# A change to a kernel

A Trainium2 kernel in raw Bass. Each change is traced through the code before it is run; then its result is given, and at the end why.

## The inputs

From the reference program:

~~~python
D_MODEL = 1024
BATCH = 1
SEQ = 512
DEPTH = 2
HEAD_DIM = 64
A_HEADS = 8
A_KV_HEADS = 2
B_HEADS = 8
B_KV_HEADS = 2
IDX_HEADS = 8
IDX_DIM = 64
WINDOW = 128
BLOCK = 128
TOPK_MAX = 256
ROPE_THETA = 10000.0
D_FF = ((-(-8 * D_MODEL // 3)) + 255) // 256 * 256
ALPHA = (2.0 * DEPTH) ** 0.25
BETA = (8.0 * DEPTH) ** -0.25
A_Q = A_HEADS * HEAD_DIM
A_KV = A_KV_HEADS * HEAD_DIM
B_Q = B_HEADS * HEAD_DIM
B_KV = B_KV_HEADS * HEAD_DIM
I_Q = IDX_HEADS * IDX_DIM
I_K = IDX_DIM
I_W = IDX_HEADS
_PIECES = [A_Q, A_KV, A_KV, B_Q, B_KV, B_KV, I_Q, I_K]
SPLITS = [int(v) for v in np.cumsum(_PIECES)]
D_IN = SPLITS[-1] + I_W
kernel_name = "hybrid_swa_sink_dsa_deepnorm_adaln"
_drawn_inputs = setup_inputs
def setup_inputs(seed: int = 0) -> dict:
    key = jax.random.key(seed)
    ks = jax.random.split(key, 20)
    f32 = jnp.float32
    nrm = lambda k, shape, s: jax.random.normal(k, shape, f32) * s
    x = nrm(ks[0], (BATCH, SEQ, D_MODEL), 1.0)
    c = nrm(ks[1], (BATCH, D_MODEL), 1.0)
    offset = jax.random.randint(ks[2], (BATCH, 1), 0, 1024, dtype=jnp.int32)
    positions = offset + jnp.arange(SEQ, dtype=jnp.int32)[None, :]
    w_ada = nrm(ks[3], (DEPTH, D_MODEL, 6 * D_MODEL), 0.5 * D_MODEL ** -0.5)
    b_ada = nrm(ks[4], (DEPTH, 6 * D_MODEL), 0.01)
    col_scale = np.ones((D_IN,), np.float32)
    col_scale[SPLITS[1]:SPLITS[2]] = BETA
    col_scale[SPLITS[4]:SPLITS[5]] = BETA
    w_in = nrm(ks[5], (DEPTH, D_MODEL, D_IN), D_MODEL ** -0.5) * jnp.asarray(col_scale)
    attn_sinks = nrm(ks[6], (DEPTH, A_HEADS), 1.0)
    g_a = 1.0 + nrm(ks[7], (DEPTH, A_Q), 0.02)
    g_b = 1.0 + nrm(ks[8], (DEPTH, B_Q), 0.02)
    w_o = nrm(ks[9], (DEPTH, A_Q + B_Q, D_MODEL), BETA * (A_Q + B_Q) ** -0.5)
    ln1_g = 1.0 + nrm(ks[10], (DEPTH, D_MODEL), 0.02)
    ln1_b = nrm(ks[11], (DEPTH, D_MODEL), 0.02)
    w_gate = nrm(ks[12], (DEPTH, D_MODEL, D_FF), D_MODEL ** -0.5)
    w_up = nrm(ks[13], (DEPTH, D_MODEL, D_FF), D_MODEL ** -0.5)
    w_down = nrm(ks[14], (DEPTH, D_FF, D_MODEL), BETA * D_FF ** -0.5)
    ln2_g = 1.0 + nrm(ks[15], (DEPTH, D_MODEL), 0.02)
    ln2_b = nrm(ks[16], (DEPTH, D_MODEL), 0.02)
    return {"x": x, "c": c, "positions": positions, "w_ada": w_ada, "b_ada": b_ada,
            "w_in": w_in, "attn_sinks": attn_sinks, "g_a": g_a, "g_b": g_b, "w_o": w_o,
            "ln1_g": ln1_g, "ln1_b": ln1_b, "w_gate": w_gate, "w_up": w_up, "w_down": w_down,
            "ln2_g": ln2_g, "ln2_b": ln2_b}
def setup_inputs(seed=0):
    import zlib
    import numpy as np
    out = dict(_drawn_inputs(seed))
    spreads = {}
    factors = {'attn_sinks': 4.013, 'g_a': 6.032, 'g_b': 5.72}
    for name, (base, spread) in spreads.items():
        noise = np.random.default_rng([zlib.crc32(name.encode()), seed]).standard_normal(out[name].shape)
        drawn = base * np.exp(spread * noise) if base else spread * noise
        out[name] = __import__('jax').numpy.asarray(drawn.astype(out[name].dtype))
    for name, factor in factors.items():
        out[name] = (out[name] * factor).astype(out[name].dtype)
    return out
~~~

## The kernel

This version passes the check below. Parts that the changes do not touch are left out, as marked.

~~~python
from contextlib import ExitStack
import numpy as np
import concourse.bass as bass
from concourse import mybir
F32 = mybir.dt.float32
F32R = mybir.dt.float32r
I32 = mybir.dt.int32
ALU = mybir.AluOpType
ACT = mybir.ActivationFunctionType
P = 128
D_MODEL, SEQ, DEPTH = 1024, 512, 2
HD = 64
HEADS = 8
# ... lines 14 to 21 left out
KD = D_MODEL // P
# ... lines 23 to 25 left out
PW = 1024
# ... lines 27 to 34 left out
RING = 4
# ... lines 36 to 45 left out
SC_AT = (None, 0, 256, 640)
SC_W = 1152
P_RING = 4
QB_BANK = 5
QB_FREE = 40
PAIRS_FROM = 48
PT_RING = 4
DVE_HEADS = (3, 7)
LAG_T, LAG_V = 3, 5
LAG_NORM, LAG_ROOT, LAG_SCALE, LAG_Y, LAG_SPLIT = 6, 7, 8, 11, 12
QB_FRONT = 3
# ... lines 57 to 64 stand in the diff
AFFINE_AT = (4, 8, 18, 28)
EARLY_ROUNDS = 2
INDEX_ROUNDS = 3
ROUNDS_AT = {1: [5 * n // 2 for n in range(TOPK // 8 - EARLY_ROUNDS)],
             2: [8, 12, 16, 19, 24, 26, 29] + [39, 41, 43, 46, 48, 50, 52],
             3: [1 + 13 * n // 4 for n in range(TOPK // 8 - EARLY_ROUNDS - INDEX_ROUNDS)]}
ROUND_TILES = {i: [t for t in IDX_TILES if i in ROUNDS_AT[t]] for i in range(64)}
MASKS_AT = {36: (1,), 41: (3,), 54: (2,)}
SH1, SC1, SH2, SC2, GT1, GT2 = range(6)
ADA_ORDER = ((0, SH1), (0, SC1), (0, SH2), (0, GT1), (0, SC2), (1, SH1), (1, SC1), (1, SH2), (1, SC2),
             (0, GT2), (1, GT1), (1, GT2))
# ... lines 76 to 86 left out
def build_trunk(nc, x, c_col, positions, inv_freq, weights, w_ada, b_ada, b_gate, ln_col, ln_row, sinks, g_col, out):
    with ExitStack() as ctx:
        def sb(name, shape, dt=F32, on=ctx):
            return on.enter_context(nc.sbuf_tensor(name, shape, dt))
        def sem(name):
            return ctx.enter_context(nc.semaphore(name))
        bank = [ctx.enter_context(nc.psum_tensor(f"bank{i}", [P, 512], F32)) for i in range(8)]
# ... lines 94 to 100 left out
        ada_w = sb("ada_w", [P, RING, PW])
        ada_acc = sb("ada_acc", [P, 2, PW])
        gt_row = sb("gt_row", [P, D_MODEL])
        g_row = sb("g_row", [P, D_MODEL])
        b_row = sb("b_row", [P, D_MODEL])
        ident = sb("ident", [P, P])
        ones = sb("ones", [P, P])
# ... lines 108 to 110 left out
        cc = sb("cc", [P, 2, KD])
# ... lines 112 to 128 left out
        exp_first = sb("exp_first", [P, 1])
        sb("ahead_of_shared", [P, 32])
        with ExitStack() as att:
            pq = sb("pq", [P, 2, T, 512], on=att)
            pk = sb("pk", [P, T, 256], on=att)
            v_b = sb("v_b", [P, T, P + HD], on=att)
            v_a = sb("v_a", [P, T, P + HD], on=att)
            wi = sb("wi", [P, T, HEADS], on=att)
            qT = sb("qT", [P, 2, PAIRS, SEQ], on=att)
            kiT = sb("kiT", [P, SEQ], on=att)
            kT = sb("kT", [P, 2, KV_HEADS, SEQ], on=att)
# ... lines 140 to 145 stand in the diff
        keys = kT[:].rearrange("p a b s -> p (a b s)")
        first_ada = [ada_w[:, n, :] for n in range(RING)]
        first_ada += [queries[:, n * PW:(n + 1) * PW] for n in range(4)]
        first_ada += [keys[:, n * PW:(n + 1) * PW] for n in range(2)]
        first_ada += [pT[:, 2 * n:2 * n + 2, :].rearrange("p a s -> p (a s)") for n in range(2)]
        first_ada += [pq[:, 0, 2 * n:2 * n + 2, :].rearrange("p a s -> p (a s)") for n in range(2)]
        first_ada += [pk[:].rearrange("p t n -> p (t n)"), g_row[:]]
        with ExitStack() as ffn:
            gu_hi = sb("gu_hi", [P, FG[0], SEQ], F32R, on=ffn)
            gu_lo = sb("gu_lo", [P, FG[0], SEQ], F32R, on=ffn)
            silu_g = sb("silu_g", [P, 2, SEQ], on=ffn)
# ... lines 157 to 160 left out
        ada_in = [sem(f"ada_in{i}") for i in range(RING)]
# ... lines 162 to 181 left out
        keys_zeroed = sem("keys_zeroed")
        y_normed = sem("y_normed")
        y_squared = sem("y_squared")
        roped = sem("roped")
# ... lines 186 to 190 left out
        tables_ready = sem("tables_ready")
# ... lines 192 to 208 left out
        y_ready = sem("y_ready")
        y_transposed = sem("y_transposed")
        yT_hi = sem("yT_hi")
        yT_lo = sem("yT_lo")
        z_done = sem("z_done")
        xhat_ready = sem("xhat_ready")
        affine_done = sem("affine_done")
        gate_read = sem("gate_read")
        gu_ready = sem("gu_ready")
        gu_hi_ready = sem("gu_hi_ready")
        gu_lo_ready = sem("gu_lo_ready")
# ... lines 220 to 225 stand in the diff
        gate_in = [sem("gate_in0"), sem("gate_in1")]
        gt_spread = sem("gt_spread")
        gt_taken = sem("gt_taken")
        dve_step = sem("dve_step")
        rope_angle = sem("rope_angle")
        rope_table = sem("rope_table")
# ... lines 232 to 237 stand in the diff
            return g % 2 if g < 5 else int(g not in (9, 11))
        def converted(l, p):
            return l * NP + p + 1
        def used(l, p):
            return RING + l * NP + p + 1
        def gained(p):
            l, j = p // NP, (p % NP - WO_P) % 4
            return [(slice(kk * 512, (kk + 1) * 512), gcol[:, l, j // 2, (2 * j + kk) % 4:(2 * j + kk) % 4 + 1])
                    for kk in range(2)]
        def slot(l, p):
            return (l * NP + p) % RING
        def place(q, t):
            return WO0_ORDER.index(t) if q == WO0 else t
# ... lines 251 to 303 left out
        def rope_views(c, t):
            heads = (8, 4, 8, 2, 8)[c]
            v = pk[:, t, 0:heads * HD] if c in (1, 3) else pq[:, (c // 2) % 2, t, :]
# ... lines 307 to 309 left out
        def rotate(engine, c, t, src=None):
# ... lines 311 to 318 left out
        def rotate_sum(engine, c, t):
            _, (v, a, b) = rope_views(c, t)
            return engine.tensor_tensor(v, a, b, ALU.add)
# ... lines 322 to 341 left out
                    sp.dma_start(w_raw[:, s, :], weights[i * RING + s]).then_inc(raw_in[s], 16)
            for t in range(T):
                for half in range(2):
                    sp.wait_ge(out_ready, 2 * t + half + 1)
                    cols = slice(half * HALF, (half + 1) * HALF)
                    sp.dma_start(out[t][:, cols], xs[:, t, cols]).then_inc(out_done, 16)
            sp.wait_ge(out_done, 16 * 2 * T)
        @block.gpsimd
        def _(pool):
            fetched = [2 * KD]
# ... lines 352 to 358 stand in the diff
                    fetched[0] += 1
            def rsqrt(l, r):
                n = rs_index(l, r)
                pool.wait_ge(rs_asked, n + 1)
                nc.gpsimd.tensor_tensor(rs_out[:, n:n + 1], rs_in[:, n:n + 1], minus_half[:], ALU.pow)\
                    .then_inc(rs_done, 1)
            def rope(l, c, t):
                pool.wait_ge(proj_evac, at_evac(l, c, t))
                if c == 0 and t == 0:
                    pool.wait_ge(h_lo, at_tile(2 * l, T - 1))
# ... lines 369 to 391 left out
            def affine(stage, t):
                pool.wait_ge(row_in, 32 * stage)
                pool.wait_ge(x_transposed, at_tile(stage, t))
                for half in range(2):
                    cols = slice(half * HALF, (half + 1) * HALF)
                    m = nc.gpsimd.tensor_tensor(xs[:, t, cols], xs[:, t, cols], g_row[:, cols], ALU.mult)
                m.then_inc(affine_scaled, 1)
                pool.wait_ge(affine_scaled, t + 1)
                for half in range(2):
                    cols = slice(half * HALF, (half + 1) * HALF)
                    m = nc.gpsimd.tensor_tensor(xs[:, t, cols], xs[:, t, cols], b_row[:, cols], ALU.add)
                m.then_inc(affine_done, 1)
            def ln_rows(stage):
                if stage > 1:
                    pool.wait_ge(affine_done, at_tile(stage - 2, T - 1))
                pool.dma_start(g_row[:], ln_row[stage - 1, 0:1, :].to_broadcast([P, D_MODEL])).then_inc(row_in, 16)
                pool.dma_start(b_row[:], ln_row[stage - 1, 1:2, :].to_broadcast([P, D_MODEL])).then_inc(row_in, 16)
# ... lines 409 to 411 left out
            nc.gpsimd.memset(ones[:], 1.0).then_inc(consts, 1)
            pool.wait_ge(pool_step, 3)
            nc.gpsimd.affine_select(out=ident[:], in_=ident[:], compare_op=ALU.not_equal, fill=1.0, base=0,
                                    pattern=[[-1, P]], channel_multiplier=1).then_inc(consts, 1)
            nc.gpsimd.affine_select(out=band[:, 0:P], in_=band[:, 0:P], compare_op=ALU.is_ge, fill=NEG, base=-1,
                                    pattern=[[1, P]], channel_multiplier=-1).then_inc(consts, 1)
            nc.gpsimd.affine_select(out=band[:, P:2 * P], in_=band[:, P:2 * P], compare_op=ALU.is_ge, fill=NEG,
                                    base=0, pattern=[[-1, P]], channel_multiplier=1).then_inc(consts, 1)
            summed = 0
            for g in range(2):
                first, total = SUM_FIRST[g][:2]
                for i, n in enumerate(SUM_FIRST[g][1:]):
                    pool.wait_ge(ada_scaled, 4 * g + i + 2)
                    if i > 0:
                        pool.wait_ge(ada_summed, summed)
                    nc.gpsimd.tensor_tensor(first_ada[total], first_ada[total], first_ada[n if i else first], ALU.add)\
                        .then_inc(ada_summed, 1)
                    summed += 1
            for l in range(DEPTH):
                if l == 0:
# ... lines 432 to 438 stand in the diff
                pool.wait_ge(roped, at_roped(l, 0, T - 1))
                for g in range(KV_HEADS):
                    other = slice((1 - g) * HD, (2 - g) * HD)
                    nc.gpsimd.memset(kT[other, :, g, :], 0.0).then_inc(keys_zeroed, 1)
                    pool.wait_ge(keys_zeroed, 2 * l + g + 1)
# ... lines 444 to 457 stand in the diff
                        pool.wait_ge(roped, at_roped(l, 4, T - 1))
                        pool.dma_start(scratch[:], b_gate[2 * l].to_broadcast([P, D_MODEL])).then_inc(gate_in[0], 16)
                    if (i - LAG_ROOT) % 8 == 7 and i > LAG_ROOT:
                        rsqrt(l, (i - LAG_ROOT) // 8)
                    if i in AFFINE_AT and l > 0:
                        affine(2 * l, AFFINE_AT.index(i))
                    if i in GAIN_AT:
                        gain(l, GAIN_AT.index(i))
                    if i in WO_AT:
# ... lines 467 to 472 stand in the diff
                if l == 0:
# ... lines 474 to 480 stand in the diff
                    ada_fetch(6 * DEPTH * KD)
                ln_rows(2 * l + 2)
                for t in range(T if l + 1 < DEPTH else T - 1):
                    rsqrt(l, 12 + t)
        @block.tensor
        def _(pe):
            nc.tensor.sem_inc(piece_used, RING)
            def wait_piece(l, p):
                pe.wait_ge(hi_ready, converted(l, p))
                pe.wait_ge(lo_ready, converted(l, p))
# ... lines 491 to 494 left out
            def transpose_x(stage, t, b0):
                if stage == 0:
                    pe.wait_ge(x_in[t], 16)
                    pe.wait_ge(consts, 4)
                else:
                    pe.wait_ge(xhat_ready, at_tile(stage - 1, t))
                if t >= 2:
                    pe.wait_ge(h_scaled_dve, scaled_dve(stage, t - 2))
                    pe.wait_ge(h_scaled_act, at_tile(stage, t - 2))
                for k in range(KD):
                    m = pe.transpose(bank[b0 + 2 * (t % 2) + k // 4][:, (k % 4) * P:(k % 4 + 1) * P],
# ... lines 506 to 515 stand in the diff
                    pe.wait_ge(ada_summed, (3, 5)[g])
                part = ada_acc[:, g, :] if vector else first_ada[SUM_FIRST[g][1]]
                for k in range(KD):
                    if vector and k % 4 == 0:
                        pe.wait_ge(ada_half, (8, 18)[g] - 1 + k // 4)
                    m = pe.matmul(mod_column(g, k, MOD_WIDE[g]), part[:, k * P:(k + 1) * P],
                                  ones[:, 0:MOD_WIDE[g]], start=first and k % (512 // MOD_WIDE[g]) == 0,
                                  stop=not first, skip_group_check=True)
                if not first:
                    m.then_inc(mod_reduced, 1)
            def keep_clock(count):
                for n in range(count):
# ... lines 528 to 534 stand in the diff
                m.then_inc(gt_spread, 1)
            def fresh_piece(dst, l, p, a_hi, a_lo, rows, k0, nk, width, first, last):
                s = slot(l, p)
                pe.wait_ge(hi_ready, converted(l, p))
                for kk in range(nk):
                    cols = slice(kk * width, (kk + 1) * width)
                    pe.matmul(dst, a_hi[:, k0 + kk, rows], w_hi[:, s, cols], start=first and kk == 0, stop=False)
                    pe.matmul(dst, a_lo[:, k0 + kk, rows], w_hi[:, s, cols], start=False, stop=False)
                pe.wait_ge(lo_ready, converted(l, p))
                for kk in range(nk):
                    cols = slice(kk * width, (kk + 1) * width)
# ... lines 546 to 707 left out
            def transpose_q(l, c, t, before=None):
# ... lines 709 to 717 left out
                for j in range(4):
                    m = pe.transpose(bank[qk_bank(c, t)][:, j * P:(j + 1) * P],
                                     pq[:, (c // 2) % 2, t, j * P:(j + 1) * P], ident[:])
# ... lines 721 to 822 left out
            def out_first(l, t):
                p0, n = PHASES[WO0]
                pe.wait_ge(yT_lo, at_unit(l, UNITS.index(("B", t))))
# ... lines 826 to 843 left out
            def attention(l):
                in_bank2 = ("chunk", 3)
                for i in range(64 + LAG_Y):
# ... lines 847 to 852 left out
                    if i in QB_STEPS:
                        project_qb(l, QB_STEPS.index(i) // CP[4], QB_STEPS.index(i) % CP[4])
# ... lines 855 to 861 left out
                    if i in QB_AT:
                        transpose_q(l, 4, QB_AT.index(i), in_bank2)
                        in_bank2 = ("qb", QB_AT.index(i))
# ... lines 865 to 867 left out
            def gate_up(l, g):
# ... lines 869 to 893 left out
                    return product_of(w_lo, hT_hi, last=True)
                def wait_turn(j, i):
                    pe.wait_ge(hi_ready, i * 4 + converted(l, GU_P[g] + j))
                    pe.wait_ge(lo_ready, i * 4 + converted(l, GU_P[g] + j))
                    pe.wait_ge(gate_read if j % 2 == 0 else gu_ready, i * 2 + (gu_before(l, g) + j // 2 + 1))
                def product(j, cols):
                    s = (s0 + j) % RING
                    for k in range(KD):
                        w = slice(k * P, (k + 1) * P)
                        m = split_product(bank[b0 + j][:, cols], w_hi[:, s, w], w_lo[:, s, w],
# ... lines 904 to 910 stand in the diff
                    m.then_inc(mod_reduced, 1)
                if g == 0:
                    for half in range(2):
                        for j in range(4):
                            m = first_product(j, half)
                            if half == 1:
                                m.then_inc(piece_used, 1)
                            elif j == 1:
                                transpose_x(2 * l + 1, T - 1, 0)
                else:
# ... lines 921 to 1027 left out
        def _(act):
            conv = [0]
            def convert(l, upto):
                while conv[0] < min(l * NP + upto, DEPTH * NP):
# ... lines 1032 to 1037 left out
                    nc.scalar.activation(w_hi[:, p % RING, :], w_raw[:, p % RING, :], ACT.Copy).then_inc(hi_ready, 1)
                    conv[0] += 1
            def build_h(stage, t, b0, upto):
# ... lines 1041 to 1048 left out
                for k in range(dve_chunks(stage, t), KD):
                    m = nc.scalar.activation(h_part(stage, t)[:, k * P:(k + 1) * P],
                                             bank[b0 + 2 * (t % 2) + k // 4][:, (k % 4) * P:(k % 4 + 1) * P],
                                             ACT.Identity, scale=hcoef[:, stage, 0, k:k + 1],
                                             bias=hcoef[:, stage, 1, k:k + 1])
                m.then_inc(h_scaled_act, 1)
                convert(stage // 2, upto)
                act.wait_ge(h_scaled_act, at_tile(stage, t))
                act.wait_ge(h_scaled_dve, scaled_dve(stage, t))
                nc.scalar.activation(hT_hi[:, :, t * P:(t + 1) * P],
                                     h_part(stage, t)[:].rearrange("p (k s) -> p k s", k=KD), ACT.Copy)\
                    .then_inc(h_hi, 1)
            def evacuate(l, c, t):
# ... lines 1062 to 1067 stand in the diff
                        act.wait_ge(p_transposed, 64 * l)
                    nc.scalar.activation(pq[:, (c // 2) % 2, t, :], src[:], ACT.Copy).then_inc(proj_evac, 1)
                elif c == 1:
                    if l > 0:
                        act.wait_ge(qk_transposed, at_chunk(l - 1, 3, t))
                    for d in range(2):
                        nc.scalar.activation(pk[:, t, d * HD:(d + 1) * HD], src[:, 0:HD], ACT.Copy)
                    nc.scalar.activation(pk[:, t, P:2 * P], src[:, HD:HD + P], ACT.Copy)
                    nc.scalar.activation(v_b[:, t, 0:P], src[:, HD + P:HD + 2 * P], ACT.Copy)
                    nc.scalar.activation(v_b[:, t, P:P + HD], src[:, HD + P:2 * HD + P], ACT.Copy)
                    nc.scalar.activation(wi[:, t, :], src[:, HD + 2 * P:HD + 2 * P + HEADS], ACT.Copy,
                                         scale=HEADS ** -0.5 * HD ** -0.5).then_inc(proj_evac, 1)
                else:
                    act.wait_ge(qk_transposed, at_chunk(l, 1, t))
# ... lines 1082 to 1087 stand in the diff
                    act.wait_ge(idx_scored, 24 * (l + 1))
                nc.scalar.activation(qT[:, (c // 2) % 2, :, t * P:(t + 1) * P],
                                     bank[qk_bank(c, t)][:].rearrange("p (j s) -> p j s", j=4), ACT.Copy)\
                    .then_inc(qk_ready, 1)
            def copy_keys(l, c):
                act.wait_ge(qk_transposed, at_chunk(l, c, T - 1))
                if c == 1:
                    nc.scalar.activation(kiT[:], bank[4][:], ACT.Copy).then_inc(qk_ready, 1)
                for g in range(KV_HEADS):
                    half = slice(g * HD, (g + 1) * HD)
                    nc.scalar.activation(kT[half, c // 2, g, :], bank[5 if c == 1 else 0][half, :], ACT.Copy)\
# ... lines 1099 to 1103 left out
            def exponential(l, u, h):
# ... lines 1105 to 1108 left out
                nc.scalar.activation(p, p, ACT.Exp, scale=-1.0, bias=nmax[:, u % 2, h:h + 1],
                                     accum_out=rowsum[:, u % 2, h:h + 1]).then_inc(probs, 1)
            def copy_p(l, u, h):
# ... lines 1112 to 1115 left out
                nc.scalar.activation(pT[:, h % PT_RING, 0:hi - lo], bank[6 + h % 2][:, 0:hi - lo], ACT.Copy)\
# ... lines 1117 to 1120 left out
            def square_y(l, u):
                act.wait_ge(y_normed, at_unit(l, u))
                nc.scalar.activation(bank[u % 2][:], y[:, u % 2, :], ACT.Square, scale=512 ** -0.5,
                                     accum_out=mean_sq[:, u % 2, :]).then_inc(y_squared, 1)
            def scale_y(l, u):
# ... lines 1126 to 1128 left out
                nc.scalar.activation(y[:, u % 2, :], y[:, u % 2, :], ACT.Copy, scale=rs_out[:, n:n + 1])\
                    .then_inc(y_ready, 1)
            def split_y(l, u):
# ... lines 1132 to 1134 left out
                nc.scalar.activation(hT_hi[:, k0:k0 + 4, t * P:(t + 1) * P],
                                     bank[2][:].rearrange("p (k s) -> p k s", k=4), ACT.Copy).then_inc(yT_hi, 1)
            def attention(l):
                for i in range(64 + LAG_SPLIT):
# ... lines 1139 to 1147 left out
                    if i - 1 in QB_STEPS[CP[4] - 1::CP[4]]:
                        evacuate(l, 4, QB_STEPS.index(i - 1) // CP[4])
# ... lines 1150 to 1152 left out
                    if i in QB_AT:
                        copy_q(l, 4, QB_AT.index(i))
                    if i in WO_AT:
                        convert(l, WO_P + WO_AT.index(i) + 1)
            def feed(l, g):
# ... lines 1158 to 1160 left out
                with act.Fori(0, FG[g] // 2) as i:
                    for f in range(2):
# ... lines 1163 to 1165 left out
                        for j in (2 * f + 4, 2 * f + 5):
# ... lines 1167 to 1169 left out
                            nc.scalar.activation(w_hi[:, s, :], w_raw[:, s, :], ACT.Copy).then_inc(hi_ready, 1)
                        act.wait_ge(gu_ready, i * 2 + (f0 + f + 1 + 2))
                        nc.scalar.activation(gu_hi[:, bass.ds(i * 2 + f, 1), :], gu[:, f:f + 1, :], ACT.Copy)\
                            .then_inc(gu_hi_ready, 1)
                conv[0] += 4 * (FG[g] // 2)
            act.dma_start(cc[:, 0, :], c_col).then_inc(c_in, 16)
# ... lines 1176 to 1181 left out
            nc.scalar.activation(cc[:, 1, :], cc[:, 0, :], ACT.Silu).then_inc(rope_table, 1)
            nc.scalar.sem_inc(gate_read, 2)
            act.wait_ge(rope_table, 1)
            for n in SUM_FIRST[0] + SUM_FIRST[1]:
                act.wait_ge(ada_first_in[n], 16)
                nc.scalar.activation(first_ada[n], first_ada[n], ACT.Copy, scale=cc[:, 1, n % KD:n % KD + 1])\
                    .then_inc(ada_scaled, 1)
            act.wait_ge(rope_angle, 1)
            nc.scalar.activation(angles[:, 1, 0:256], bank[5][:, 0:2 * P], ACT.Sin).then_inc(rope_table, 1)
            convert(0, 1)
            build_h(0, 0, 4, 0)
            convert(0, 2)
            for t in range(1, T):
                build_h(0, t, 4, (None, 3, 4, 4)[t])
            for l in range(DEPTH):
# ... lines 1197 to 1207 stand in the diff
                convert(l, C0P[3] + 1)
                copy_keys(l, 1)
                for n in range(6):
                    for h in range(4):
                        relu(l, n // 2, 4 * (n % 2) + h)
                    if n == 0:
                        convert(l, C0P[3] + 2)
                    elif n <= T:
                        evacuate(l, 2, n - 1)
                convert(l, C0P[4] + 3)
                for t in range(T):
# ... lines 1219 to 1250 left out
        def _(dve):
# ... lines 1252 to 1259 left out
                while conv[0] < min(l * NP + upto, DEPTH * NP):
                    p = conv[0]
                    dve.wait_ge(hi_ready, p + 1)
                    if WO_P + 4 <= p % NP < WO_P + 8:
                        dve.wait_ge(weight_gained, 8 * l + p % NP - WO_P + 1)
                        dve.wait_ge(lo_ready, p)
                    nc.vector.tensor_tensor(w_lo[:, p % RING, :], w_raw[:, p % RING, :],
                                            w_hi[:, p % RING, :].bitcast(F32), ALU.subtract).then_inc(lo_ready, 1)
                    conv[0] += 1
            def ada_group(g, k0=0, k1=KD):
# ... lines 1270 to 1276 stand in the diff
                    if (g, i) == (0, 1):
                        dve.wait_ge(pos_in, 16 * 2)
                        rope_tables()
                    dve.wait_ge(ada_first_in[n], 16)
                    for half in range(2):
                        cols = slice(half * HALF, (half + 1) * HALF)
                        done = 8 * g + 2 * i + half
                        out = ada_acc[:, g, cols] if n == VECTOR_FIRST[g][-1] else bank[half][:]
                        c = cc[:, 1, n % KD:n % KD + 1]
                        if i == 0:
# ... lines 1287 to 1289 left out
                        else:
                            dve.wait_ge(ada_half, done - 1)
                            m = nc.vector.scalar_tensor_tensor(out=out, in0=first_ada[n][:, cols], scalar=c,
                                                               in1=bank[half][:], op0=ALU.mult, op1=ALU.add)
                        m.then_inc(ada_half, 1)
            def ada_piece(n, k, g):
                dve.wait_ge(ada_in[n % RING], 16 * ((n - 2 * KD) // RING + 1))
                acc = ada_acc[:, acc_of(g), :]
                if k == 0:
                    if g == 11:
                        dve.wait_ge(gt_spread, 2)
                    elif g >= 2:
                        dve.wait_ge(mod_reduced, columns_to(g - 2))
                    nc.vector.tensor_scalar(acc, ada_w[:, n % RING, :], cc[:, 1, 0:1], None, ALU.mult)\
                        .then_inc(ada_used, 1)
                else:
                    nc.vector.scalar_tensor_tensor(out=acc, in0=ada_w[:, n % RING, :], scalar=cc[:, 1, k:k + 1],
                                                   in1=acc, op0=ALU.mult, op1=ALU.add).then_inc(ada_used, 1)
            def take_mod(g, b):
                dve.wait_ge(mod_reduced, columns_to(g))
                if g == 0:
                    for k in (0, 4):
                        m = nc.vector.tensor_tensor(mod[:, g, k:k + 4], bank[2 + k // 4][:, 0:4 * P:P],
                                                    modb[:, g, k:k + 4], ALU.add)
                else:
                    sums = bank[b][:, 0:64 * KD:64] if g == 1 else bank[b][:, 0:KD]
                    m = nc.vector.tensor_tensor(mod[:, g, :], sums, modb[:, g, :], ALU.add)
                m.then_inc(mod_taken, 1)
                dve.wait_ge(mod_taken, columns_to(g))
            def h_coefficients(stage):
                l, second = stage // 2, stage % 2
                sh = mod[:, ADA_ORDER.index((l, (SH1, SH2)[second])), :]
                sc = mod[:, ADA_ORDER.index((l, (SC1, SC2)[second])), :]
                nc.vector.scalar_tensor_tensor(out=hcoef[:, stage, 0, :], in0=sc, scalar=1.0,
                                               in1=lnc[:, stage, 0, :], op0=ALU.add, op1=ALU.mult)
                step(nc.vector.scalar_tensor_tensor(out=hcoef[:, stage, 1, :], in0=sc, scalar=1.0,
                                                    in1=lnc[:, stage, 1, :], op0=ALU.add, op1=ALU.mult))
                nc.vector.tensor_tensor(hcoef[:, stage, 1, :], hcoef[:, stage, 1, :], sh, ALU.add)\
                    .then_inc(coef_ready, 1)
                dve.wait_ge(coef_ready, stage + 1)
            def take_gate(l, which, b):
                dve.wait_ge(gate_in[which], 16 * (l + 1))
                dve.wait_ge(gt_spread, 2 * l + which + 1)
                for half in range(2):
                    cols = slice(half * HALF, (half + 1) * HALF)
                    m = nc.vector.scalar_tensor_tensor(out=gt_row[:, cols], in0=bank[b + half][:], scalar=1.0,
                                                       in1=scratch[:, cols], op0=ALU.add, op1=ALU.add)
                m.then_inc(gt_taken, 1)
                dve.wait_ge(gt_taken, 2 * l + which + 1)
            def scale_h(stage, t, b0):
                dve.wait_ge(x_transposed, at_tile(stage, t))
                parts_free(dve, stage, t)
                for k in range(dve_chunks(stage, t)):
                    m = nc.vector.tensor_scalar(h_part(stage, t)[:, k * P:(k + 1) * P],
                                                bank[b0 + 2 * (t % 2)][:, k * P:(k + 1) * P],
                                                hcoef[:, stage, 0, k:k + 1], hcoef[:, stage, 1, k:k + 1],
                                                ALU.mult, ALU.add)
# ... lines 1347 to 1368 left out
            def add_index_head(l, i, h):
# ... lines 1370 to 1378 left out
                else:
                    nc.vector.scalar_tensor_tensor(out=sc, in0=part, scalar=weight, in1=sc, op0=ALU.mult, op1=ALU.add)\
                        .then_inc(idx_acc, 1)
                dve.wait_ge(idx_acc, n + 1)
                if h == HEADS - 1:
                    own = scores[:, SC_AT[t] + t * P:SC_AT[t] + w]
                    step(nc.vector.tensor_tensor(own, own, band[:, P:2 * P], ALU.add))
# ... lines 1386 to 1409 left out
            def mask_scores(l, u, h):
# ... lines 1411 to 1426 left out
                nc.vector.tensor_tensor_reduce(out=prob[:, n % P_RING, 0:hi - lo], in0=s_bank(n)[:, 0:hi - lo],
                                               in1=mask, scale=-(HD ** -0.5), scalar=start, op0=ALU.add,
# ... lines 1429 to 1439 left out
            def norm_y(l, u):
# ... lines 1441 to 1444 left out
                if kind == "A":
                    dve.wait_ge(sink_exp, 4 * l + u + 1)
                    step(nc.vector.tensor_tensor(es[:, b, :], rowsum[:, b, :], es[:, b, :], ALU.add))
# ... lines 1448 to 1456 left out
            def ask_root(l, u):
                n = rs_index(l, u)
                dve.wait_ge(y_squared, at_unit(l, u))
                nc.vector.tensor_scalar(rs_in[:, n:n + 1], mean_sq[:, u % 2, :], RMS_EPS, None, ALU.add)\
# ... lines 1461 to 1468 left out
            def residual(l, q, t, first):
# ... lines 1470 to 1477 left out
                step(nc.vector.scalar_tensor_tensor(out=xs[:, t, cols], in0=xs[:, t, cols],
                                                    scalar=ALPHA if first else 1.0, in1=ztmp[:],
                                                    op0=ALU.mult, op1=ALU.add))
# ... lines 1481 to 1483 left out
            def moments(l, second, t):
# ... lines 1485 to 1487 left out
                nc.vector.tensor_scalar(rs_in[:, r:r + 1], mean_var[:, t, 1:2], LN_EPS, None, ALU.add)\
# ... lines 1489 to 1494 left out
            def output_tile(t):
                r = rs_index(DEPTH - 1, 12 + t)
                dve.wait_ge(row_in, 32 * 2 * DEPTH)
                for half in range(2):
                    cols = slice(half * HALF, (half + 1) * HALF)
                    m = nc.vector.scalar_tensor_tensor(out=xs[:, t, cols], in0=xs[:, t, cols],
                                                       scalar=mean_var[:, t, 0:1], in1=g_row[:, cols],
# ... lines 1502 to 1507 left out
                for half in range(2):
                    cols = slice(half * HALF, (half + 1) * HALF)
                    nc.vector.scalar_tensor_tensor(out=xs[:, t, cols], in0=xs[:, t, cols],
                                                   scalar=rs_out[:, r:r + 1], in1=b_row[:, cols],
                                                   op0=ALU.mult, op1=ALU.add).then_inc(out_ready, 1)
# ... lines 1513 to 1534 left out
            def affine(stage, t):
                dve.wait_ge(row_in, 32 * stage)
                dve.wait_ge(x_transposed, at_tile(stage, t))
                step(nc.vector.tensor_tensor(xs[:, t, :], xs[:, t, :], g_row[:], ALU.mult))
                nc.vector.tensor_tensor(xs[:, t, :], xs[:, t, :], b_row[:], ALU.add).then_inc(affine_done, 1)
                dve.wait_ge(affine_done, at_tile(stage - 1, t))
            def rope_tables():
# ... lines 1542 to 1555 left out
                step(nc.vector.tensor_scalar(turns[:, 128:256], ang, 1.0 / two_pi, 0.25, ALU.mult, ALU.add))
                step(nc.vector.tensor_scalar(turns, turns, magic, None, ALU.add))
                step(nc.vector.tensor_scalar(turns, turns, -magic, None, ALU.add))
                r = angles[:, 1, 0:256]
                for i in range(2):
                    m = nc.vector.scalar_tensor_tensor(out=r[:, i * 128:(i + 1) * 128],
                                                       in0=turns[:, i * 128:(i + 1) * 128], scalar=-float(c1),
                                                       in1=ang, op0=ALU.mult, op1=ALU.add)
                step(m)
                step(nc.vector.scalar_tensor_tensor(out=r, in0=turns, scalar=-float(c2), in1=r,
                                                    op0=ALU.mult, op1=ALU.add))
                reduced = bank[5][:, 0:2 * P]
                step(nc.vector.scalar_tensor_tensor(out=reduced, in0=turns, scalar=-float(c3), in1=r,
                                                    op0=ALU.mult, op1=ALU.add))
                r = reduced
                step(nc.vector.tensor_scalar(r[:, 128:256], r[:, 128:256], float(np.float32(np.pi / 2)), None,
                                             ALU.add))
                pi = float(np.nextafter(np.float32(np.pi), np.float32(0)))
                nc.vector.tensor_scalar(r, r, pi, -pi, ALU.min, ALU.max).then_inc(rope_angle, 1)
            def rope_signs():
# ... lines 1576 to 1581 left out
                nc.vector.tensor_copy(cos_t[:, :, 32:64], c).then_inc(tables_ready, 1)
                dve.wait_ge(tables_ready, 1)
            def attention(l):
                for i in range(64 + LAG_SPLIT):
# ... lines 1586 to 1596 left out
                    if 0 <= i - LAG_T < 64:
                        u, h = (i - LAG_T) // 8, (i - LAG_T) % 8
                        if on_dve(u, h):
                            copy_p(l, u, h)
                    for lag, part in ((LAG_NORM, norm_y), (LAG_ROOT, ask_root), (LAG_SPLIT, split_y)):
                        if (i - lag) % 8 == 7 and i > lag:
                            part(l, (i - lag) // 8)
                    if i == 64 + LAG_ROOT:
                        take_gate(l, 0, 4)
                        if l == 0:
                            ada_group(4, 0, 4)
# ... lines 1608 to 1616 stand in the diff
                f0 = gu_before(l, g)
                s0 = slot(l, p0)
                with_ada = (l, g) == (0, 0)
                def low_half(i, j):
                    s = (s0 + j) % RING
                    dve.wait_ge(hi_ready, i * 4 + converted(l, p0 + j))
                    nc.vector.tensor_tensor(w_lo[:, s, :], w_raw[:, s, :], w_hi[:, s, :].bitcast(F32),
                                            ALU.subtract).then_inc(lo_ready, 1)
                def ada_pieces(i, acc, k0, k1):
                    for k in range(k0, k1):
                        n = 4 * KD + k
                        dve.wait_ge(ada_in[n % RING], i * (16 * KD // RING) + 16 * ((n - 2 * KD) // RING + 1))
# ... lines 1629 to 1635 stand in the diff
                        m.then_inc(ada_used, 1)
                for i0, i1 in ((0, 1), (1, 5), (5, 6)) if with_ada else ((0, FG[g] // 2),):
                    with dve.Fori(i0, i1) as i:
                        for f in range(2):
                            if with_ada and i0 > 0:
                                ada_pieces(i, ada_acc[:, acc_of(4 + i0), :], 4 * f, 4 * f + 4)
                            low_half(i, 2 * f + 4)
                            dve.wait_ge(piece_used, i * 4 + used(l, p0 + 2 * f + 1))
                            dve.wait_ge(gate_read, i * 2 + (f0 + f + 1 + 2))
                            nc.vector.tensor_tensor(gu[:, f, :], bank[GU_BANK[g] + 2 * f + 1][:], silu_g[:, f, :],
                                                    ALU.mult).then_inc(gu_ready, 1)
# ... lines 1647 to 1653 left out
                        if with_ada and i1 == 5:
                            dve.wait_ge(mod_reduced, i + 4)
                            nc.vector.tensor_tensor(mod[:, bass.ds(i + 4, 1), :],
                                                    bank[3][:, 0:KD].unsqueeze(1),
                                                    modb[:, bass.ds(i + 4, 1), :], ALU.add).then_inc(mod_taken, 1)
# ... lines 1659 to 1663 left out
            nc.vector.sem_inc(ada_used, 2 * KD)
# ... lines 1665 to 1680 left out
                convert(0, (2, 4, 4, 4)[t])
            for l in range(DEPTH):
                convert(l, 4)
                if l == 0:
                    for t in range(2):
                        rope_direct(t)
                    convert(l, C0P[1] + 1)
                    ada_group(2, 0, 2)
                    convert(l, C0P[1] + 2)
                    for t in range(2, T):
                        rope_direct(t)
# ... lines 1692 to 1706 stand in the diff
                    if n < 2:
                        convert(l, C0P[3] + n + 1)
                    if n >= 6 - INDEX_ROUNDS:
                        top_max(3)
                        top_replace(3)
                convert(l, C0P[4] + 3)
                top_rounds(0, EARLY_ROUNDS)
                convert(l, C0P[4] + 4)
                if l == 0:
                    take_mod(2, 2)
                attention(l)
                residual(l, WO0, WO0_ORDER[1], True)
                if l == 0:
                    ada_group(4, 7)
# ... lines 1721 to 1739 left out
                for half in range(2):
# ... lines 1741 to 1744 left out
                    if (l, half) == (0, 0):
                        ada_group(10)
# ... lines 1747 to 1749 left out
                if l == 0:
                    ada_group(11)
# ... lines 1752 to 1796 left out
def kernel(x, c, positions, w_ada, b_ada, w_in, attn_sinks, g_a, g_b, w_o,
# ... lines 1798 to 1806 left out
    one, zero = np.ones((D_MODEL,), np.float32), np.zeros((D_MODEL,), np.float32)
# ... lines 1808 to 1811 left out
    before = np.concatenate([np.stack([one, zero])[None], rows[:-1]])
# ... lines 1813 to 1836 left out
~~~

## The check

Each version is built for the chip and then run in the instruction-level simulator with its race detector on. The run must end, and the outputs must be finite and agree with the reference within bounds. A version can fail by a data race, a semaphore race, a deadlock, NaN or inf, wrong values, a read of memory that it has not written, or a refusal by the build. The simulator fills memory that was never written with NaN and refuses most reads of bytes that still belong to an earlier tile. The race detector takes semaphore waits and drains, with what follows from them, as order. Queue order serves between TensorE's matmuls and transposes, except in the row-tile case below; on another engine it does not order a compute instruction's write after an earlier compute instruction's read, whatever the distance. It also counts as data races, when nothing orders them, two engines on one PSUM bank and 32-partition quadrant, reads included; two matmuls from different row tiles of one tiling mode into one bank and quadrant; and two Pool instructions in which different Q7 cores both read or both write the same 16 partitions, the cores being counted from each operand's start partition. A wait on an engine's compute instruction covers its earlier compute instructions. Most reads of SBUF or PSUM bytes last written under another tensor's name are refused, padding included.

## Change 1, to the kernel above

~~~diff
--- before.py
+++ after.py
@@ -57,8 +57,7 @@
 QB_STEPS = (None,) * QB_FRONT + (1,) + tuple(4 + 5 * n // 2 for n in range((T - 1) * CP[4]))
 ROPE_AT = tuple(QB_STEPS[CP[4] * t + CP[4] - 1] + 2 for t in range(T))
 QB_AT = (9, 21, 30, 45)
-ASIDE_AT = (12, 18, 24, 30)
-ASIDE_FROM = 3 * KD + 4
+ASIDE = range(2 * KD + 4, 3 * KD)
 WO_AT = (42, 47, 52, 57)
 GATE_AT = 63
 GAIN_AT = (39, 44, 49, 54, 58, 60, 62, 64)
@@ -140,6 +139,8 @@
             scores = sb("scores", [P, SC_W], on=att)
             pT = sb("pT", [P, PT_RING, 512], on=att)
         prob = pq[:, 1]
+        aside = [g_row[:], b_row[:]]
+        aside += [pq[:, 1, 2 * n:2 * n + 2, :].rearrange("p a s -> p (a s)") for n in range(2)]
         y = pk[:].rearrange("p t n -> p (t n)").rearrange("p (b n) -> p b n", b=2)
         angles = pq[:, 1, 0:2]
         queries = qT[:].rearrange("p a b s -> p (a b s)")
@@ -220,6 +221,8 @@
         ada_used = sem("ada_used")
         ada_half = sem("ada_half")
         ada_scaled = sem("ada_scaled")
+        aside_scaled = sem("aside_scaled")
+        aside_summed = sem("aside_summed")
         ada_summed = sem("ada_summed")
         mod_taken = sem("mod_taken")
         mod_reduced = sem("mod_reduced")
@@ -232,6 +235,8 @@
         def mod_column(g, k, n):
             b, at = (2 + k // 4, (k % 4) * P) if g == 0 else (6, k * 64)
             return bank[b][:, at:at + n]
+        def ada_count(n):
+            return n if n <= ASIDE[0] else n - len(ASIDE)
         def columns_to(g):
             return sum(v not in (GT1, GT2) for _, v in ADA_ORDER[:g + 1])
         def acc_of(g):
@@ -352,7 +357,10 @@
             def ada_fetch(upto):
                 while fetched[0] < upto:
                     n = fetched[0]
-                    pool.wait_ge(ada_used, n - RING + 1)
+                    if n - RING in ASIDE:
+                        pool.wait_ge(aside_scaled, n - RING - ASIDE[0] + 1)
+                    else:
+                        pool.wait_ge(ada_used, ada_count(n - RING + 1))
                     if n < 2 * KD + RING:
                         pool.wait_ge(mod_reduced, 2)
                     pool.dma_start(ada_w[:, n % RING, :], w_ada[n // KD, n % KD]).then_inc(ada_in[n % RING], 16)
@@ -432,7 +440,13 @@
                     ada_fetch(2 * KD + 4 + RING)
                     pool.wait_ge(tables_ready, 1)
                 if l == 0:
-                    ada_fetch(3 * KD + 4)
+                    ada_fetch(3 * KD + 2)
+                    for i in range(1, 4):
+                        pool.wait_ge(aside_scaled, i + 1)
+                        if i > 1:
+                            pool.wait_ge(aside_summed, i - 1)
+                        nc.gpsimd.tensor_tensor(aside[0], aside[0], aside[i], ALU.add).then_inc(aside_summed, 1)
+                        ada_fetch(3 * KD + (2, 4, 4)[i - 1])
                 else:
                     for t in range(T):
                         rope(l, 0, t)
@@ -444,14 +458,12 @@
                 if l == 0:
                     pool.wait_ge(small_in, 16 * 4)
                 if l == 0:
-                    ada_fetch(ASIDE_FROM + RING)
+                    ada_fetch(4 * KD + RING)
                 for t in range(T):
                     rope(l, 2, t)
                 for t in range(T):
                     rope_keys(l, t)
                 for i in range(64 + LAG_ROOT):
-                    if i in ASIDE_AT and l == 0:
-                        ada_fetch(ASIDE_FROM + RING + ASIDE_AT.index(i) + 1)
                     if i in ROPE_AT:
                         rope(l, 4, ROPE_AT.index(i))
                     if i == ROPE_AT[-1]:
@@ -467,6 +479,7 @@
                         gained_low_half(l, WO_AT.index(i))
                 if l == 0:
                     ada_fetch(5 * KD + RING)
+                    pool.wait_ge(mod_reduced, 3)
                 ln_rows(2 * l + 1)
                 for t in range(T):
                     rsqrt(l, 8 + t)
@@ -474,7 +487,7 @@
                     base = 5 * KD + RING
                     with pool.Fori(0, FG[0] // 2) as i:
                         for j in range(KD):
-                            pool.wait_ge(ada_used, i * KD + (base + j - RING + 1))
+                            pool.wait_ge(ada_used, i * KD + ada_count(base + j - RING + 1))
                             pool.dma_start(ada_w[:, j % RING, :], w_ada[i + (base + j) // KD, (base + j) % KD])\
                                 .then_inc(ada_in[j % RING], 16)
                     fetched[0] = base + KD * FG[0] // 2
@@ -506,10 +519,15 @@
                                      xs[:, t, k * P:(k + 1) * P], ident[:])
                 m.then_inc(x_transposed, 1)
             def reduce_mod(g, b):
-                pe.wait_ge(ada_used, (g + 1) * KD)
+                pe.wait_ge(ada_used, ada_count((g + 1) * KD))
+                if g == 2:
+                    pe.wait_ge(aside_summed, 3)
                 for k in range(KD):
                     m = pe.matmul(bank[b][:, k:k + 1], ada_acc[:, g % 2, k * P:(k + 1) * P], ones[:, 0:1],
-                                  start=True, stop=True)
+                                  start=True, stop=g != 2)
+                    if g == 2:
+                        m = pe.matmul(bank[b][:, k:k + 1], aside[0][:, k * P:(k + 1) * P], ones[:, 0:1],
+                                      start=False, stop=True)
                 m.then_inc(mod_reduced, 1)
             def first_mod(g, vector, first):
                 if not vector:
@@ -528,7 +546,7 @@
                     pe.matmul(bank[7][:, 0:2 * P], ident[:], band[:], start=True, stop=True)
             def spread_gate(l, which, b):
                 g = ADA_ORDER.index((l, (GT1, GT2)[which]))
-                pe.wait_ge(ada_used, (g + 1) * KD)
+                pe.wait_ge(ada_used, ada_count((g + 1) * KD))
                 for half in range(2):
                     m = pe.matmul(bank[b + half][:], ones[:], ada_acc[:, acc_of(g), half * 512:(half + 1) * 512],
                                   start=True, stop=True)
@@ -904,7 +922,7 @@
                                           hT_hi[:, k, cols], hT_lo[:, k, cols], k == 0, k == KD - 1)
                     return m
                 def reduce_ada(i):
-                    pe.wait_ge(ada_used, i * KD + 5 * KD)
+                    pe.wait_ge(ada_used, i * KD + ada_count(5 * KD))
                     for k in range(KD):
                         m = pe.matmul(bank[3][:, k:k + 1], ada_acc[:, 1, k * P:(k + 1) * P], ones[:, 0:1],
                                       start=True, stop=True)
@@ -1062,6 +1080,8 @@
                 wait_phase(act, l, c, t)
                 src = bank[QB_BANK if c == 4 else BANKS[c] + t]
                 if c in (0, 2, 4):
+                    if l == 0 and c == 2:
+                        act.wait_ge(aside_summed, 3)
                     if l > 0 and c == 0:
                         act.wait_ge(qk_transposed, at_chunk(l - 1, 4, t))
                     elif l > 0 and c == 2:
@@ -1082,6 +1102,15 @@
                     nc.scalar.activation(pk[:, t, 0:P], src[:, 0:P], ACT.Copy)
                     nc.scalar.activation(v_a[:, t, 0:P], src[:, P:2 * P], ACT.Copy)
                     nc.scalar.activation(v_a[:, t, P:P + HD], src[:, P:P + HD], ACT.Copy).then_inc(proj_evac, 1)
+            def scale_aside(i):
+                n = ASIDE[i]
+                act.wait_ge(ada_in[n % RING], 16 * ((n - 2 * KD) // RING + 1))
+                if i < 2:
+                    act.wait_ge(mod_reduced, 2)
+                else:
+                    act.wait_ge(tables_ready, 1)
+                nc.scalar.activation(aside[i], ada_w[:, n % RING, :], ACT.Copy, scale=cc[:, 1, n % KD:n % KD + 1])\
+                    .then_inc(aside_scaled, 1)
             def copy_q(l, c, t):
                 act.wait_ge(qk_transposed, at_chunk(l, c, t))
                 if c == 4 and t == 0:
@@ -1197,11 +1226,17 @@
                 for c in range(2):
                     if c == 1:
                         convert(l, C0P[2] + 2)
+                    if c == 1 and l == 0:
+                        scale_aside(0)
+                        scale_aside(1)
                     for t in range(T):
                         if (l, c) != (0, 0):
                             evacuate(l, c, t)
                         if c == 0 and t == 1:
                             convert(l, C0P[1] + 2)
+                    if c == 1 and l == 0:
+                        scale_aside(2)
+                        scale_aside(3)
                     convert(l, C0P[c + 1] + 3 + c)
                 for t in range(T):
                     copy_q(l, 0, t)
@@ -1270,7 +1305,7 @@
                 for k in range(k0, k1):
                     n = g * KD + k
                     if k > 0:
-                        dve.wait_ge(ada_used, n)
+                        dve.wait_ge(ada_used, ada_count(n))
                     ada_piece(n, k, g)
             def first_vector(g):
                 for i, n in enumerate(VECTOR_FIRST[g]):
@@ -1608,9 +1643,6 @@
                         residual(l, WO0, WO0_ORDER[0], True)
                         if l == 0:
                             ada_group(4, 4, 7)
-                    if i in ASIDE_AT and l == 0:
-                        n = ASIDE_FROM + ASIDE_AT.index(i)
-                        ada_group(n // KD, n % KD, n % KD + 1)
                 conv[0] += 4
             def feed(l, g):
                 p0 = GU_P[g]
@@ -1629,7 +1661,7 @@
                         if k == 0:
                             m = nc.vector.tensor_scalar(acc, ada_w[:, n % RING, :], cc[:, 1, 0:1], None, ALU.mult)
                         else:
-                            dve.wait_ge(ada_used, i * KD + n)
+                            dve.wait_ge(ada_used, i * KD + ada_count(n))
                             m = nc.vector.scalar_tensor_tensor(out=acc, in0=ada_w[:, n % RING, :],
                                                                scalar=cc[:, 1, k:k + 1], in1=acc,
                                                                op0=ALU.mult, op1=ALU.add)
@@ -1692,15 +1724,15 @@
                     convert(l, C0P[1] + 3)
                     ada_group(2, 2, 4)
                     convert(l, C0P[1] + 4)
-                    ada_group(2, 4, 6)
                     convert(l, C0P[2] + 1)
-                    ada_group(2, 6, 8)
                 convert(l, C0P[2] + 2)
+                if l == 0:
+                    ada_group(3, 0, 2)
                 for t in range(T):
                     rope(l, 1, t)
                 convert(l, C0P[3])
                 if l == 0:
-                    ada_group(3, 0, 4)
+                    ada_group(3, 2, 8)
                 for n in range(6):
                     for h in range(4):
                         add_index_head(l, n // 2, 4 * (n % 2) + h)
~~~

### Trace

1. The hunks, in order.
- `ASIDE = range(20, 24)` replaces `ASIDE_AT` and `ASIDE_FROM` (KD = 8).
- `aside` = `g_row`, `b_row`, `pq[:, 1, 0:2]`, `pq[:, 1, 2:4]`, each [128, 1024] fp32.
- New semaphores `aside_scaled`, `aside_summed`; helper `ada_count`.
- Pool `ada_fetch`: slots of pieces 20..23 are freed by `aside_scaled`.
- Pool: three adds into `aside[0]`, with fetches between them.
- Pool: `ada_fetch(36)` before the ropes; the fetches in attention go.
- Pool: `mod_reduced >= 3` before `ln_rows(1)`; the loop's wait goes through `ada_count`.
- PE: `reduce_mod(2)` gains matmuls on `aside[0]`; three waits go through `ada_count`.
- ACT: `evacuate(0, 2, t)` waits `aside_summed >= 3`; `scale_aside` is called four times.
- DVE: waits go through `ada_count`; group 2 stops at k = 4; group 3 moves ahead of attention.

2. Counting `ada_used`. It starts at 16 (`sem_inc(ada_used, 2 * KD)`). DVE pieces 16..19 give 17..20, pieces 24..31 give 21..28, piece 32 gives 29. `ada_count` is n for n <= 20, else n - 4.
- `ada_group(2, 2, 4)`: n = 18, 19 wait 18, 19, the previous piece.
- `ada_group(3, ...)`: n = 25 waits 21, n = 31 waits 27, again the previous piece.
- `reduce_mod(2)`: `ada_count(24)` = 20. `spread_gate` g = 3: `ada_count(32)` = 28. `reduce_ada(i)`: `i * KD` + 36, where 36 is the end of group 4.
- The wrong range of `ada_count`, 21..23, would arise in `ada_fetch` at n = 24..26; those take the `aside_scaled` branch.

The counts agree.

3. Ring slots of `ada_w`. Fetch n = 20..23 waits `ada_used` 17..20, the readers of pieces 16..19. Fetch 24..27 waits `aside_scaled` 1..4, ACT's reads of slots 0..3. Fetch 28 waits `ada_count(25)` = 21, piece 24; fetch 35 waits 28, piece 31. `scale_aside(0)` waits `ada_in[0] >= 16 * ((20 - 16) // 4 + 1)` = 32, the second DMA on that slot. The third DMA there (n = 24) is issued only after `aside_scaled >= 1`, which follows that wait, so the value 32 has one meaning.

4. Progress on Pool. The first `ada_fetch(24)` needs DVE's `ada_group(2, 2, 4)`, as before. `ada_fetch(26)` needs `scale_aside(0)` and `(1)`. Trip i = 1 adds after `aside_scaled >= 2` and fetches nothing. Trip i = 2 needs `scale_aside(2)`, which stands behind `evacuate(0, 1, t)`, then fetches 26, 27 (`aside_scaled` 3, 4). Trip i = 3 adds the last. Do those ACT steps need anything Pool does later? Their converts need `w_raw` and earlier `piece_used`. DVE reaches `ada_group(3, 0, 2)` after `convert(l, C0P[2] + 2)`, whose `hi_ready` ACT gives just before `scale_aside(0)`; pieces 24, 25 then arrive. At l = 0 the c = 0 ropes are DVE's `rope_direct`, earlier still. No cycle shows here; `wait_phase` and ACT's `convert` waits are left out.

5. The later fetch. `ada_fetch(36)` now precedes `rope(l, 2, t)` and needs `ada_used >= 28`, all of `ada_group(3, 2, 8)`. Before the change the same spot fetched to 32 and waited for piece 27, which DVE ran at the same place, after `convert(l, C0P[3])`. DVE's pieces 28..31 depend on Pool's fetches 28..31, each waiting on the piece four back, and on DVE's own earlier steps. The chain advances without the ropes. Piece 24 (k = 0) waits `mod_reduced >= columns_to(1)` = 2, long met.

6. `evacuate(0, 2, t)` waits `aside_summed >= 3`. Pool's adds need `aside_scaled` and, ahead of them, `tables_ready >= 1` and DVE's pieces 16..19. This wait orders ACT's write of `pq[:, 1, t, :]` after Pool's reads of `aside[2]`, `aside[3]`, and cannot be circular.

7. Pool adds among themselves. Each reads and writes `g_row` on partitions 0..127, so core k handles the same 16 partitions in every operand. Trips 2 and 3 wait `aside_summed >= 1, 2` before touching `aside[0]` again. All operands are SBUF, legal for Pool.

8. `g_row` as `aside[0]`. It is `first_ada[15]`: written by DMA, then read by DVE's `first_vector(1)`, which scales it and sums it into `ada_acc`. `scale_aside(0)` waits `mod_reduced >= 2`, which follows `ada_summed` 5 and `ada_half` 18 through PE's `first_mod`. That covers all earlier users. Its next writer, `ln_rows(1)`, now follows `mod_reduced >= 3`, which `reduce_mod(2)`'s last matmul increments; matmuls complete in program order per the Trainium skill, "TensorE: Matmul & The Clock Gate". `b_row` is not in `first_ada`; ACT writes it whole before Pool's read, and the `ln_rows` DMA comes after `mod_reduced >= 3`, hence after `aside_summed >= 3`.

9. `aside[2]` covers the same bytes as `angles = pq[:, 1, 0:2]`. Who last touched them? DVE's `rope_tables` writes and reads `angles[:, 1, 0:256]`, ACT's Sin overwrites it, and DVE's `rope_signs` builds the tables, ending with `tensor_copy(cos_t[:, :, 32:64], c).then_inc(tables_ready, 1)`. `scale_aside(2)` waits `tables_ready >= 1`, and a wait on that DVE instruction covers DVE's earlier ones. `rope_signs` follows the Sin if it reads its result; its first lines are left out. `aside[3]` = `pq[:, 1, 2:4]` takes the same wait; `first_ada` uses only `pq[:, 0]`. The temporaries `a`, `b` of `rope_views`, used by `rope_direct` at about the same time, are defined in left-out lines. All four views are written and read under their own tensor's name.

10. `reduce_mod(2, b)`. For each k: `start=True` on column k from `ada_acc[:, 0]`, then `start=False` from `aside[0]`. By the Trainium skill, "PSUM — Partial Sum Buffer", the first matmul clears the bank's written bits, not its data, and sets column k; the second adds there. At k + 1 the bits of column k clear after its group is finished, and the value stays for `take_mod(2, 2)`. The sum is pieces 16..19 plus pieces 20..23, the latter scaled by `cc[:, 1, 4..7]`, which matches `n % KD`. ACT wrote `cc[:, 1]` itself and waited `rope_table >= 1`.

11. Removed blocks. DVE's `ada_group(2, 4, 8)` and the attention pieces 28..31 carried only `ada_in` and `ada_used` waits; Pool's attention fetches carried `ada_used` waits. Before, `ada_used >= 24` held PE's `reduce_mod(2)` until DVE passed `convert(l, C0P[2] + 1)`; now 20 plus `aside_summed >= 3` holds it until ACT is past `evacuate(0, 1, 3)`. `spread_gate` for g = 3 formerly waited on DVE's attention step 30 and now on an earlier point. Did its write to banks b, b + 1 lean on that? DVE's `take_gate(l, 0, 4)` at step 71 suggests that it comes late in attention, beyond step 30; its call site is left out.

12. Accumulators. `acc_of(3)` = 1 and `acc_of(2)` = 0, so the earlier group 3 does not meet PE's read of `ada_acc[:, 0]`. Group 4 reuses half 0 after `mod_reduced >= columns_to(2)` = 3. Fetches 32..35 are present by then. Space does not grow; two semaphores are added.

13. Weighing. Counts, ring slots and the PSUM grouping close on printed lines; for the progress of the queues no cycle shows on them. The riskiest new access is ACT's write of `aside[2]` over `angles`, closed by `act.wait_ge(tables_ready, 1)`, with `act.wait_ge(aside_summed, 3)` guarding the reuse. The remaining risk is a race with an unprinted user of `pq[:, 1]`, or a cycle through the left-out waits. The forecast is a pass.

Verdict before the run: it passes the check (chance of passing: 66 in 100).

### Result

The version failed with a data race.

~~~text
RaceCondition: Serialization hazard (Pool instruction with Q7 core 4 writing SBUF partitions 64-79 then Pool instruction with Q7 core 0 writing SBUF partitions 64-79): the earlier instruction is Pool instruction #32 and engine Pool is only synchronized with Pool instructions through #29 when the current instruction issues; two Q7 cores both reading, or both writing, the same 16 SBUF partitions at the same time can corrupt data and hang the Pool engine (seen on trn2 hardware). Make the Pool engine wait for the earlier instruction's completion before it issues the current one.
Earlier instruction:
I-203 :  PL TensorTensor wait:S[aside_summed]>=2 out=[dt.float32@g_row_set:[[1024, 128], [1, 1024]]] in=[dt.float32@g_row_set:[[1024, 128], [1, 1024]], dt.float32@pq_set+3072:[[4096, 128], [1, 1024]]] op=AluOpType.add  update:S[aside_summed]++1
Current instruction:
I-205 :  PL Memset wait:S[roped]>=4 out=[dt.float32@kT_set+131072:[[2048, 64], [1024, 2], [1, 512]]] mode=Const constant=0  update:S[keys_zeroed]++1
~~~

## Trying a fix

The message sets the third add, Pool #32, against the first `memset(kT[other, :, g, :], 0.0)`. For g = 0 `other` is partitions 64..127. Cores are counted from the start partition, so core 0 writes 64-79 there, while core 4 writes 64-79 of `aside[0]` in the add. The add at i = 3 waits `aside_summed >= 2`, which covers only the second add; with fetches 26 and 27 as #30 and #31 that is #29. Its own increment to 3 is awaited by ACT and PE, never by Pool, and `roped >= 4` at l = 0 comes from DVE's ropes, which need no add. The added loop set this off. Pool has to see its third add finished before the memset. A wait right after the loop does this once, only at l = 0; the memsets' successors already wait `keys_zeroed`.

~~~diff
--- before.py
+++ after.py
@@ -448,4 +448,5 @@
                         nc.gpsimd.tensor_tensor(aside[0], aside[0], aside[i], ALU.add).then_inc(aside_summed, 1)
                         ada_fetch(3 * KD + (2, 4, 4)[i - 1])
+                    pool.wait_ge(aside_summed, 3)
                 else:
                     for t in range(T):
~~~

Pool now issues the memset only after the third add has completed on all cores, so cores 4 and 0 cannot both write partitions 64-79. The wait cannot deadlock: it needs only an add already issued, whose inputs Pool awaited before. No count or space total moves. What remains is a second fault behind the first, most likely an unprinted user of `pq[:, 1]` or of the gate's banks. The printed waits give no sign of one. Chance of passing: 85 in 100.

The patched version passed the check.

The run confirms that this wait removes the reported hazard and that no other fault shows in the check; the patched version was not run on a chip. The patch cures the fault: Pool itself now waits for the third add. It gives up only the overlap of that add's tail with the first `memset` of `kT`. The same wait directly before the `memset`, behind the `roped` wait, would serve as well. That DVE's ropes raise `roped` at l = 0 rests partly on left-out lines.

## Why change 1 failed

The rule that decides the case comes from the check: two Pool instructions race where different Q7 cores both read or both write the same 16 partitions, whatever the tensors, and nothing, neither a wait nor an explicit drain, orders the second after the first. The Trainium skill, "GPSIMD Engine Reference", agrees that consecutive Pool instructions are no barrier between cores.

Before the change, the `mod_reduced >= 2` wait in `ada_fetch` stood ahead of this `memset` and covered Pool's first sums, likely all of them, through PE's `ada_summed` wait. It still stands there, but the new adds come after it, so it does not cover them.

The trace in hindsight. Step 7 is where the trace stopped short: "Each reads and writes `g_row` on partitions 0..127, so core k handles the same 16 partitions in every operand." That holds between the adds, but no step went on to the compute instruction after the last of them, although the printed kernel has the `roped` wait and the `memset` loop directly after the lines of that hunk.

Step 13 then ranked ACT's write of `aside[2]` as the riskiest access and forecast a pass, which the run contradicted. Its account of the remaining risk, an unprinted user of `pq[:, 1]` or a cycle through left-out waits, was also incomplete: the race lay between two Pool instructions on printed lines. The counts in steps 2 to 5 hold on recount, and the patched version passed with them unchanged.

To carry over. When a change adds Pool compute instructions, compare the start partitions of their operands with those of the other Pool compute instructions that no wait or explicit drain separates from them, before and after, even on another tensor. Where different cores would both read or both write the same 16 partitions, check that a wait on Pool or an explicit drain, directly or through what follows from it, orders the later instruction after the earlier one's completion.
